# A change to a kernel

A Trainium2 kernel in raw Bass. Each change is traced through the code before it is run; then its result is given, and at the end why.

## The inputs

From the reference program:

~~~python
D_MODEL = 1024
BATCH = 1
SEQ = 256
DEPTH = 2
HEAD_DIM = 64
A_HEADS = 8
B_HEADS = 4
C_HEADS = 4
A_WIDTH = A_HEADS * HEAD_DIM
B_WIDTH = B_HEADS * HEAD_DIM
C_WIDTH = C_HEADS * HEAD_DIM
MIX_WIDTH = A_WIDTH + B_WIDTH + C_WIDTH
MOBA_BLOCK = 256
MOBA_TOPK = 3
MOBA_QCHUNK = 128
RET_CHUNK = 256
MLSTM_CHUNK = 128
PAD_MULT = 256
CONV_K = 4
RMS_EPS = 1e-6
HEAD_NORM_EPS = 1e-5
ROPE_BASE = 10000.0
SPLIT_SIZES = [A_WIDTH] * 4 + [B_WIDTH] * 4 + [C_WIDTH] * 5 + [C_HEADS, C_HEADS]
N_IN = sum(SPLIT_SIZES)
CTX_LEN = 256
GRID_W = 64
NA_HEADS = 6
NA_WIN_H = 8
NA_WIN_W = 16
NA_QBLK_W = 16
NA_KBLK_W = NA_QBLK_W + NA_WIN_W
SW_HEADS = 6
SW_KV_HEADS = 2
SW_WINDOW = 128
SW_BLOCK = 128
CONV_DIM = 256
CONV_WIDTH = 31
D_FF = 2816
EPS = 1e-6
NEG_INF = -1e30
N_BRANCH = 3
N_MOD = 9
A_DIM = NA_HEADS * HEAD_DIM
B_Q_DIM = SW_HEADS * HEAD_DIM
B_KV_DIM = SW_KV_HEADS * HEAD_DIM
IN_DIM = 3 * A_DIM + B_Q_DIM + 2 * B_KV_DIM + 2 * CONV_DIM + N_BRANCH * D_MODEL
def setup_inputs(seed=0):
    out = dict(first_inputs(seed))
    for name, value in second_inputs(seed + 1).items():
        if name != "x":
            out[name + "_2"] = value
    return out
def setup_inputs(seed=0):
    import zlib
    import numpy as np
    out = dict(_drawn_inputs(seed))
    spreads = {}
    factors = {'conv_b': 4.732,
     'ret_norm_w': 5.351,
     'mlstm_norm_w': 6.667,
     'b_gate_2': 8.0,
     'na_rpb_2': 8.0,
     'sw_sink_2': 8.0,
     'conv_dw_b_2': 6.837,
     'conv_ln_g_2': 3.577,
     'conv_ln_b_2': 8.0}
    for name, (base, spread) in spreads.items():
        noise = np.random.default_rng([zlib.crc32(name.encode()), seed]).standard_normal(out[name].shape)
        drawn = base * np.exp(spread * noise) if base else spread * noise
        out[name] = __import__('jax').numpy.asarray(drawn.astype(out[name].dtype))
    for name, factor in factors.items():
        out[name] = (out[name] * factor).astype(out[name].dtype)
    return out
~~~

## The kernel

This version passes the check below. Parts that the changes do not touch are left out, as marked.

~~~python
import concourse.bass as bass
from concourse import mybir
DEPTH = 2
D = 1024
# ... lines 5 to 11 stand in the diff
         (7, X_), (8, X_), (9, X_))
class Unit:
    def __init__(self, src, mode, buf, stage, kb, first, last):
        self.src, self.mode, self.buf, self.stage, self.kb = src, mode, buf, stage, kb
        self.first, self.last = first, last
        self.kt = src[3]
        self.cols = sum(b - a for a, b in src[4])
# ... lines 19 to 23 left out
        self.kind, self.l, self.i, self.bank, self.before, self.c0, self.n = kind, l, i, bank, before, c0, n
        self.halves = range(c0 // 256, (c0 + n + 255) // 256)
        self.cols = slice(c0, c0 + n)
def mix(**steps):
    out = []
    for name, n in steps.items():
        if name == "D":
            n *= 2
        out += [((2 * i + 1) / (2 * n), name) for i in range(n)]
    return [name for _, name in sorted(out, key=lambda x: x[0])]
def plan():
    U, S, T, order = [], [], [], []
    in_bank, ropes, att = {}, {}, {}
    turn = [0]
    def tile(kind, l, i, n, bank=None, c0=0):
# ... lines 39 to 44 left out
    def unit(src, mode, buf, stage, kb=0, first=True, last=True):
        U.append(Unit(src, mode, buf, stage, kb, first, last))
        return len(U) - 1
    def passes(units, halves):
        for c0, n in halves:
            for u, kind, l, i in units:
                S.append(Step(u, c0, n, [tile(kind, l, i, n, c0=c0)]))
    BOTH = ((256, 256), (0, 256))
    def feat(w, l, c0, nt, kind, buf, stage, n, i0=0, halves=None):
        us = [(unit((w, l, 0, 8, ((c0 + 128 * i, c0 + 128 * i + 128),)), "f", buf, stage), kind, l, i0 + i) for i in range(nt)]
# ... lines 55 to 59 left out
    def tokm(w, l, cols, kts, kind, buf, stage, nq, banks=None):
        ts = [tile(kind, l, q, sum(b - a for a, b in cols), banks and banks[q]) for q in range(nq)]
        k = 0
        for kt in kts:
            S.append(Step(unit((w, l, k, kt, cols), "t", buf, stage, k, k == 0, k + kt == 8), 0, nq, ts))
            k += kt
    def pairs(w, l, k0, kt, kind, buf, stage, kb, n, i0=0, nu=4):
# ... lines 67 to 88 stand in the diff
                    att[l, j - 2] = T[tile("att", l, j - 2, 256)]
            return ["A"] * n
        feat("w_in", l, 1536, 2, "silu", "H1", l, 256, 8)
        order += mix(D=2, M=2) + heads(0, 1)
        feat("w_in", l, 1792, 2, "silu", "H1", l, 256, 10)
# ... lines 94 to 107 stand in the diff
    BORDER += ["D", "H", "N", "N", "D", "N", "V"]
    BORDER += ["D", "N", "N", "S", "N", "H", "D", "N"]
    BORDER += ["D", "N", "N", "S", "D", "V", "N", "N"]
    BORDER += ["D", "N", "V", "D", "N", "N"]
# ... lines 112 to 128 stand in the diff
                passes([x], ((0, n),))
# ... lines 130 to 136 stand in the diff
        w = "w_in_2"
        def qa(tiles, halves):
            passes([(unit((w, l, 0, 8, ((128 * i, 128 * i + 128),)), "f", "H", norm), "qa", l, i) for i in tiles], halves)
# ... lines 140 to 188 left out
        feat("w_out_2", l, 0, 8 - HELD, "wo", "M", l, nq)
        us = [(unit(("w_out_2", l, 0, 8, ((128 * i, 128 * i + 128),)), "f", "M", l), "wo", l, i) for i in range(8 - HELD, 8)]
        passes(us, BOTH)
# ... lines 192 to 199 stand in the diff
    order += mixer(1, True, 7) + NORM
    order += ffn(5, 1, "2", 256, 0, 0, 0) + NORM
# ... lines 202 to 205 left out
        S[e].closes = True
# ... lines 207 to 211 left out
    out, n, by_hand, lag, norm = [], dict(D=0, V=0, H=0, S=0), False, 0, 0
# ... lines 213 to 238 left out
    order = out + ["V"] * (len(S) - n["V"])
# ... lines 240 to 243 left out
    def inc(self, *name):
        self.n += 1
        self.value[name] = self.n
        return self.sem, 1
    def same(self, *name):
        self.value[name] = self.n
    def at(self, *name):
        if not self.sealed:
            return self.sem, 0
        return self.sem, self.value[name]
# ... lines 254 to 256 left out
    def wait_ge(self, sem, value):
        if value > self.had.get(sem.name, 0):
            self.e.wait_ge(sem, value)
            self.had[sem.name] = value
class Counting:
    def then_inc(self, *a):
        return self
# ... lines 264 to 267 left out
def program(nc, t, out):
# ... lines 269 to 273 left out
    U, S, T, order, ROPE, ATT = plan()
    NU = len(U)
    sb = lambda n, s, d=f32: nc.alloc_sbuf_tensor(n, s, d)
# ... lines 277 to 280 left out
    CST = sb("CST", [128, 5 * 128 + 64])
    IDN, TRI, ROT, CAU, CAT = (CST[:, 128 * i:128 * i + 128] for i in range(5))
# ... lines 283 to 286 left out
    SM = sb("SM", [128, 112])
    MR = sb("MR", [128, 2, 16])
# ... lines 289 to 291 left out
    K = 1024
    def at(name, off, shape, d=f32):
        return nc.alloc_sbuf_tensor_at(name, shape, d, offset=R0 + int(off * K))
# ... lines 295 to 300 left out
    SQ = at("SQ", 132.5, [128, 2, 512])
# ... lines 302 to 337 stand in the diff
    V2 = at("V2", 64, [128, 4, 512])
# ... lines 339 to 341 left out
    CV = at("CV", 108.5, [128, 2, 512])
# ... lines 343 to 345 left out
    UT = at("UT", 98, [128, 3, 512])
    RT2 = at("RT2", 96, [128, 256])
    ACC = at("ACC", 32, [128, 8, 512])
    LT = at("LT", 48, [128, 2, 512])
# ... lines 350 to 354 left out
    PS = [nc.alloc_psum_tensor(f"PS{i}", [128, 512], f32) for i in range(8)]
# ... lines 356 to 359 left out
    pd, ad, vd, gd = (signal(f"dense_{e}") for e in ("pe", "act", "dve", "pool"))
    pn, an, vn, gn = (signal(f"norm_{e}") for e in ("pe", "act", "dve", "pool"))
    pm, am, vm, gm = (signal(f"mlstm_{e}") for e in ("pe", "act", "dve", "pool"))
    pr, ar, vr, gr = (signal(f"ret_{e}") for e in ("pe", "act", "dve", "pool"))
    pa, aa, va = (signal(f"att1_{e}") for e in ("pe", "act", "dve"))
    pb, ab, vb = (signal(f"att2_{e}") for e in ("pe", "act", "dve"))
    pl, al, vl, gl = (signal(f"ln_{e}") for e in ("pe", "act", "dve", "pool"))
# ... lines 367 to 372 left out
    d_cst, d_x2, d_cs2, d_one, d_rpb, d_bm, d_cb, d_out = (
# ... lines 374 to 381 left out
    def half(x, h):
# ... lines 383 to 390 stand in the diff
    m8 = lambda i: MA[:, 16 + 8 * i:24 + 8 * i].rearrange("p (a b) -> p a b", b=4)
    LS, T1, T2, BB, RR, UU, NU_, WI, EM, DN = (m8(i) for i in range(10))
# ... lines 393 to 398 stand in the diff
    def keys2(x):
        return (2, 2) if x >= 2 else (0, 4)
    def tensor_program(e):
        q = Waits(e)
        def mm(o, l, r, start=True, stop=True):
            return e.matmul(o, l, r, start=start, stop=stop)
# ... lines 405 to 418 left out
        def operand(un, k, halves):
            l, kk = un.stage, un.kb + k
# ... lines 421 to 423 left out
            if un.buf == "H":
                for s in halves:
                    q.wait_ge(*vn.at("h", l, kk, s))
# ... lines 427 to 433 stand in the diff
                    q.wait_ge(*va.at("y", l, kk))
                elif kk < 6:
                    q.wait_ge(*vr.at("y", l, kk - 4))
# ... lines 437 to 448 left out
        def dense():
            for x in S:
# ... lines 451 to 454 left out
                for y, (j, k) in enumerate(todo):
# ... lines 456 to 483 left out
                    elif un.last:
                        i.then_inc(*pd.inc("t", d))
# ... lines 486 to 493 stand in the diff
                    mm(P[:, i:i + 1], SS[:, c], ONE[:, 0:1], True, False)
# ... lines 495 to 506 left out
        def mlstm():
            P = PS[3]
            for l in range(DEPTH):
# ... lines 510 to 515 left out
                for c in range(2):
# ... lines 517 to 526 left out
                    for o in range(2):
# ... lines 528 to 533 left out
                        else:
# ... lines 535 to 542 stand in the diff
                    for h in range(4):
                        i = e.transpose(P[:, 128 * h:128 * h + 128], MI[:, 1, 128 * h:128 * h + 128], IDN)
                    i.then_inc(*pm.inc("tp", l, c))
# ... lines 546 to 549 left out
                    i.then_inc(*pm.inc("pv", l, c))
                    yield
# ... lines 552 to 558 stand in the diff
                        for h in range(4):
                            o = P[64 * (h % 2):64 * (h % 2) + 64, 256 + 65 * (h // 2):256 + 65 * (h // 2) + 65]
                            i = mm(o, KT[:, 64 * h:64 * h + 64], VC[:, 0, h, 0:65])
                        i.then_inc(*pm.inc("st", l))
                        yield
                    else:
                        q.wait_ge(*vm.at("state", l))
                        for o in range(2):
# ... lines 567 to 573 stand in the diff
                    yield
                for _ in range(5):
# ... lines 576 to 585 left out
        def retention():
            PO = PS[7]
            for l in range(DEPTH):
                for i in range(4):
                    P = PS[4 + i % 2]
# ... lines 591 to 597 stand in the diff
                        P = PS[4 + h % 2]
# ... lines 599 to 605 stand in the diff
                        g = h - 1
# ... lines 607 to 610 left out
                        S = PR[:, g % 2, :]
# ... lines 612 to 626 left out
        def attention1():
            for l in range(DEPTH):
                for i in range(6):
# ... lines 630 to 642 left out
                    if i < 4:
                        if i:
                            q.wait_ge(*aa.at("exp", l, i - 1, 1, 1))
                        else:
                            q.wait_ge(*vr.at("yt", l, 1))
                        q.wait_ge(*ad.at("pj", l, i))
# ... lines 649 to 656 stand in the diff
                        for a in range(2):
# ... lines 658 to 664 left out
        def attention2():
# ... lines 666 to 748 left out
        return dict(D=dense(), N=norm(), M=mlstm(), T=retention(), A=attention1(), B=attention2(), P=rope(), L=lnorm())
    def scalar_program(e):
        q = Waits(e)
        def af(o, i, f, scale=1.0, bias=0.0, acc=None):
            if acc is None:
                return e.activation(o, i, f, bias=bias, scale=scale)
            return e.activation(o, i, f, bias=bias, scale=scale, accum_out=acc)
        def square(j, i, halves):
            c = slice(256 * halves[0], 256 * halves[-1] + 256)
            o = SS[:, c] if i == 0 else SQ[:, i % 2, c]
            if i >= 3:
                for s in halves:
                    q.wait_ge(*gn.at("ss", j, i - 2, s))
            af(o, X[:, i, c], ACT.Square).then_inc(*an.inc("sq", j, i, halves[0]))
            an.same("sq", j, i, halves[-1])
# ... lines 764 to 769 left out
        def casts():
            for u in range(NU):
                high(u)
                yield
        def evictions():
            silu = [0]
            for e_ in S:
                un = U[e_.u]
                for d in e_.tiles if un.last else ():
# ... lines 779 to 788 left out
                    elif x.kind == "cobv":
                        q.wait_ge(*pd.at("t", d))
                        af(CO[:, i, :], P[:, 0:256], ACT.Tanh, scale=0.5).then_inc(*ad.inc("co", l, i))
                        af(VB[:, i, :], P[:, 256:512], ACT.Copy).then_inc(*ad.inc("ev", d))
# ... lines 793 to 799 stand in the diff
                        silu[0] += 1
                        q.wait_ge(*pd.at("t", d))
# ... lines 802 to 808 left out
                    elif x.kind == "ga":
                        q.wait_ge(*pd.at("t", d))
                        if i >= 2:
                            for s in x.halves:
                                q.wait_ge(*vd.at("gl", un.stage - 3, i - 2, s))
                        af(FT[:, i % 2, x.cols], P[:, 0:n], ACT.Tanh, scale=0.5).then_inc(*ad.inc("ga", d))
# ... lines 815 to 821 stand in the diff
                        ad.same("qa", l, i)
                    elif x.kind == "v2":
                        q.wait_ge(*pd.at("t", d))
# ... lines 825 to 852 left out
                    elif x.kind == "o0":
                        q.wait_ge(*vd.at("ev", d))
                        square(1 + l, i, (X_,))
                    elif x.kind in ("dn2", "wo"):
# ... lines 857 to 867 stand in the diff
                        if j and not s:
# ... lines 869 to 872 left out
                    q.wait_ge(d_cst, 32)
# ... lines 874 to 879 stand in the diff
                        continue
# ... lines 881 to 888 left out
        def mlstm():
# ... lines 890 to 896 stand in the diff
                q.wait_ge(*am.at("g2", l))
                q.wait_ge(*vk.at("one"))
                af(T1, T2, ACT.Ln, bias=ONE[:, 0:1]).then_inc(*am.inc("g3", l))
# ... lines 900 to 937 left out
        def retention():
            for l in range(DEPTH):
                for _ in range(15):
                    yield
                for i in range(2):
                    q.wait_ge(*vr.at("yt", l, i))
                    af(YH1[:, 4 + i, :], RT[:, :], ACT.Copy).then_inc(*ar.inc("yh", l, i))
                    yield
# ... lines 946 to 1007 left out
        def lnorm():
            for l in range(DEPTH):
                nt = 2 if l == DEPTH - 1 else 4
                for x in range(nt):
                    yield
                    yield
                    for i in range(2):
                        V = LT[:, 1, 256 + 128 * i:384 + 128 * i]
                        q.wait_ge(*vl.at("u", l, x, i))
                        af(V, LT[:, 1, 128 * i:128 * i + 128], ACT.Tanh, scale=0.5).then_inc(*al.inc("t", l, x, i))
                        q.wait_ge(*vl.at("v", l, x, i))
                        af(YH2[:, 6 + i, 128 * x:128 * x + 128], V, ACT.Copy, scale=0.5).then_inc(*al.inc("yh", l, x, i))
                    yield
        def ada():
            for l in range(DEPTH):
                q.wait_ge(d_cb, 16 * (l + 1))
                af(AR[:, :, :], CB[:, :, :], ACT.Tanh, scale=0.5).then_inc(*aw.inc("cb", l))
# ... lines 1025 to 1031 stand in the diff
            return e.tensor_tensor(out=o, in0=a, in1=b, op=op)
        def ts(o, a, s1, s2, op0, op1):
# ... lines 1034 to 1036 left out
        def stt(o, a, s, b, op0, op1, acc=None):
            if acc is None:
                return e.scalar_tensor_tensor(out=o, in0=a, scalar=s, in1=b, op0=op0, op1=op1)
            return e.scalar_tensor_tensor(out=o, in0=a, scalar=s, in1=b, op0=op0, op1=op1, accum_out=acc)
# ... lines 1041 to 1055 left out
        def evictions():
            silu = [0]
            for e_ in S:
                un = U[e_.u]
                for d in e_.tiles if un.last else ():
# ... lines 1061 to 1066 left out
                    elif x.kind == "cobv":
                        q.wait_ge(*ad.at("co", l, i))
                        ts(CO[:, i, :], CO[:, i, :], 0.5, 0.5, ALU.mult, ALU.add).then_inc(*vd.inc("co", l, i))
                    elif x.kind == "silu":
# ... lines 1071 to 1077 stand in the diff
                        q.wait_ge(*pd.at("t", d))
                        tt(X[:, i, 0:256], P[:, 0:256], X[:, i, 0:256], ALU.add).then_inc(*vd.inc("ev", d))
# ... lines 1080 to 1084 left out
                    elif x.kind == "ga":
                        f, F = un.stage - 3, FT[:, i % 2, x.cols]
# ... lines 1087 to 1090 left out
                    elif x.kind == "gb":
                        f, F = un.stage - 3, FT[:, i % 2, x.cols]
                        q.wait_ge(*pd.at("t", d))
                        for s in x.halves:
                            q.wait_ge(*vd.at("ga", f, i, s))
# ... lines 1096 to 1102 stand in the diff
                        m = 5 if x.kind == "wo" else 2 if un.stage[0] % 3 == 0 else 8
                        q.wait_ge(*pd.at("t", d))
# ... lines 1105 to 1116 left out
                    elif x.kind == "ub":
                        V = UT[:, 2, 0:n]
# ... lines 1119 to 1139 left out
                if un.last and T[e_.tiles[0]].kind == "ob2":
                    for d in e_.tiles:
                        l, i, n = T[d].l, T[d].i, T[d].n
                        q.wait_ge(*ad.at("mh", l, i))
                        stt(ML[:, i, 0:n], ACC[:, i, 0:n], 0.5, MH[:, i, 0:n].bitcast(f32), ALU.mult, ALU.subtract).then_inc(
                            *vd.inc("m", l, i))
# ... lines 1146 to 1152 stand in the diff
                if j == 0:
                    q.wait_ge(d_cst, 32)
# ... lines 1155 to 1163 left out
                if j in (2, 9):
                    for k in range(8):
                        y, g = (X[:, k, 0:256], vec("final_norm_w", k)) if j == 2 else (OUT[:, k, :], vec("final_g", k))
                        stt(y, X[:, k, 0:256], g, P[:, 0:256], ALU.mult, ALU.mult).then_inc(*vn.inc("x", j, k))
# ... lines 1168 to 1173 stand in the diff
                    q.wait_ge(*an.at("h", j, k, s))
                    if j < 2:
                        tt(L[:, k, c], N_[:, k % nb, c], H[:, k, c].bitcast(f32), ALU.subtract).then_inc(
# ... lines 1177 to 1194 left out
        def head_norm(x, sig, l, src, dst, ready):
            S, A, V, R = HN[:, x, 0:48], HN[:, x, 48:64], HN[:, x, 64:72], HN[:, x, 72:80]
# ... lines 1197 to 1217 left out
        def mlstm():
# ... lines 1219 to 1225 stand in the diff
                        ts(SM[:, 34:36], vec("mlstm_norm_w", 2 * l, 2), 0.5, None, ALU.mult, None).then_inc(*vm.inc("nw", l))
# ... lines 1227 to 1334 left out
                for i in range(2):
                    V = TM1[:, i, 256:512]
# ... lines 1337 to 1343 stand in the diff
        def retention():
            PO = PS[7]
            for l in range(DEPTH):
# ... lines 1347 to 1353 stand in the diff
                    tt(RT[:, :], P[:, 0:256], CS1[:, 1, :], ALU.mult).then_inc(*vr.inc("rt", l, i))
                    tt(A, A, CS1[:, 0, :], ALU.mult).then_inc(*vr.inc("rc", l, i))
# ... lines 1356 to 1368 left out
                for i in range(2):
                    q.wait_ge(*pr.at("y", l, i))
                    q.wait_ge(*vd.at("pj", l, 16 + i))
# ... lines 1372 to 1378 stand in the diff
                    yield
        def attention1():
            for l in range(DEPTH):
                for i in range(6):
# ... lines 1383 to 1394 left out
                    if o >= 0:
                        q.wait_ge(*pa.at("v", l, o))
                        q.wait_ge(*vd.at("pj", l, 8 + o))
                        if o:
# ... lines 1399 to 1405 stand in the diff
                        for a in range(2):
                            P = PS[4 + 3 * a][:, 0:384]
                            stt(P, ALI[:, :], 2.0 ** -(2 * i + a + 1), P, ALU.mult, ALU.add).then_inc(*va.inc("b", l, i, a))
# ... lines 1409 to 1417 left out
        def attention2():
# ... lines 1419 to 1536 left out
        def ada():
            for l in range(DEPTH):
# ... lines 1539 to 1541 left out
                for i in range(9):
                    both = l == 0 or i < 5
                    M = MR[:, i % 2, :]
                    for k in range(8):
# ... lines 1546 to 1551 left out
                        A = AR[:, y % 2, :]
# ... lines 1553 to 1559 stand in the diff
                            for s in range(2 if both else 1):
                                z = tt(MOD[:, l, i, :, s], M[:, s:16:2], vec("b_ada", 72 * l + 8 * i, 8), ALU.add)
# ... lines 1562 to 1575 left out
        def misc():
            yield
            for l in range(DEPTH):
                n = 256 if l == DEPTH - 1 else 512
                e.memset(HP[:, :, :, :], 0.0).then_inc(*vk.inc("hp0", l))
                ts(ST2[:, 216:240], vec("b_gate", 24 * l, 24), 0.5, None, ALU.mult, None).then_inc(*vk.inc("hb", l))
                ts(SM[:, 56:62], vec("sink", 6 * l, 6), -1.0, None, ALU.mult, None)
                q.wait_ge(d_bm, 16 * 24 * (l + 1))
                for x in range(2):
                    v = BM[:, x, :, :].rearrange("p h (y x) -> p (h y) x", x=64)
                    lim = bass.AP(tensor=WIN.tensor, offset=WIN.offset, ap=[list(WIN.ap[0]), [0, 24], [1, 64]])
                    z = tt(v, v, lim, ALU.min)
                z.then_inc(*vk.inc("bm", l))
                yield
        return dict(S=splits(), N=norm(), M=mlstm(), T=retention(), A=attention1(), B=attention2(), P=rope(), C=conv(),
                    L=lnorm(), E=ada(), K=misc(), V=evictions())
    def pool_program(e):
        q = Waits(e)
        def tt(o, a, b, op):
            return e.tensor_tensor(out=o, in0=a, in1=b, op=op)
        def add(j, i, halves):
            if not 1 <= i <= 5:
                return
            c = slice(256 * halves[0], 256 * halves[-1] + 256)
            for s in halves:
                q.wait_ge(*an.at("sq", j, i, s))
                if i > 1:
                    q.wait_ge(*gn.at("ss", j, i - 1, s))
            tt(SS[:, c], SS[:, c], SQ[:, i % 2, c], ALU.add).then_inc(*gn.inc("ss", j, i, halves[0]))
            gn.same("ss", j, i, halves[-1])
        def evictions():
            for e_ in S:
                un = U[e_.u]
                for d in e_.tiles if un.last else ():
                    x = T[d]
                    l, i, n = x.l, x.i, x.n
                    if x.kind in ("ob1", "ob2"):
                        br = int(x.kind[2])
                        q.wait_ge(*vd.at("ob", l, br, i))
                        if br == 2:
                            q.wait_ge(*gd.at("acc", l, 1, i))
                        tt(ACC[:, i, 0:n], ACC[:, i, 0:n], MT[:, i % 2, 0:n], ALU.add).then_inc(*gd.inc("acc", l, br, i))
                    elif x.kind == "o0":
                        add(1 + l, i, (X_,))
                    elif x.kind == "wo":
                        add(5 + 3 * l, i, x.halves)
# ... lines 1622 to 1631 stand in the diff
                q.wait_ge(*vn.at("v", j, s))
                tt(SM[:, 8 + o:10 + o], SM[:, o:o + 2], MHALF[:, 0:2], ALU.pow).then_inc(*gn.inc("pow", j, s))
                for _ in range(10):
                    yield
        def mlstm():
            for l in range(DEPTH):
                for _ in range(27):
                    yield
                q.wait_ge(*vm.at("var", l))
                tt(HN[:, 1, 72:80], HN[:, 1, 64:72], MHALF[:, 0:8], ALU.pow).then_inc(*gm.inc("pow", l))
                for _ in range(5):
                    yield
        def retention():
            for l in range(DEPTH):
                for _ in range(12):
                    yield
                q.wait_ge(*vr.at("var", l))
                tt(HN[:, 0, 72:80], HN[:, 0, 64:72], MHALF[:, 0:8], ALU.pow).then_inc(*gr.inc("pow", l))
                for _ in range(5):
                    yield
        def lnorm():
            for l in range(DEPTH):
                for x in range(2 if l == DEPTH - 1 else 4):
                    q.wait_ge(*vl.at("var", l, x))
                    tt(SM[:, 24:25], SM[:, 16:17], MHALF[:, 0:1], ALU.pow).then_inc(*gl.inc("pow", l, x))
                    yield
                    yield
                    yield
        def ada():
            def load(y):
                l, x = divmod(y, 72)
                if x >= 2:
                    q.wait_ge(*vw.at("w", l, x - 2))
                else:
                    q.wait_ge(*vw.at("cb", l))
                e.dma_start(AR[:, y % 2, :], t["w_adaT"][l, x, :, :]).then_inc(adw[y % 2], 16)
            for l in range(DEPTH):
                if l:
                    q.wait_ge(*vn.at("h", 5, 7, 0))
                src = bass.AP(tensor=t["cc"].tensor, offset=0, ap=[[0, 128], [1024, 2], [1, 1024]])
                e.dma_start(CB[:, :, :], src).then_inc(d_cb, 16)
                yield
                load(72 * l)
                for x in range(72):
                    if x < 71:
                        load(72 * l + x + 1)
                    yield
        def misc():
# ... lines 1680 to 1687 left out
            for l in range(DEPTH):
                q.wait_ge(d_rpb, 32)
                q.wait_ge(*vn.at("h", 4 + 3 * l, 0, 0))
                for r in range(4):
                    for h in range(6):
                        src = bass.AP(tensor=scr.tensor, offset=(l * 64) * 2790 + 465 * h + (7 - r) * 31 + 15,
                                      ap=[[2789, 64], [31, 4], [1, 64]])
# ... lines 1695 to 1701 stand in the diff
            e.dma_start(X[:, 4 * x:4 * x + 4, 0:256], t["xT"].rearrange("(k p) n -> p k n", p=128)[:, 4 * x:4 * x + 4, :]).then_inc(
# ... lines 1703 to 1805 left out
        name, l, k0, kt, cols = un.src
# ... lines 1807 to 1822 left out
~~~

## The check

Each version is built for the chip and then run in the instruction-level simulator with its race detector on. The run must end, and the outputs must be finite and agree with the reference within bounds. A version can fail by a data race, a semaphore race, a deadlock, NaN or inf, wrong values, a read of memory that it has not written, or a refusal by the build. The simulator fills memory that was never written with NaN and refuses most reads of bytes that still belong to an earlier tile.

## Change 1, to the kernel above

~~~diff
--- before.py
+++ after.py
@@ -5,7 +5,7 @@
 NR = 5
 NS = 3
 HELD = 3
-PARTS = ((0, 6), (6, 8), (14, 8))
+PARTS = {f: ((0, 8), (8, 6), (14, 8)) if f == 0 else ((0, 6), (6, 8), (14, 8)) for f in (0, 2, 3, 5)}
 DENSE_BANKS = (0, 1, 2)
 X_, C_ = 0, 1
 NORMS = ((0, X_), (1, X_), (3, C_), (2, X_), (3, X_), (4, C_), (4, X_), (5, C_), (5, X_), (6, C_), (6, X_), (7, C_),
@@ -67,22 +67,26 @@
         for i in range(i0, i0 + 2 * nu, 2):
             S.append(Step(unit((w, l, k0, kt, ((128 * i, 128 * i + 256),)), "f", buf, stage, kb), 0, n,
                           [tile(kind, l, i, n), tile(kind, l, i + 1, n)]))
+    def hidden(f, l, name, j0, nj):
+        us = []
+        for j in range(j0, j0 + nj):
+            us += [(f"w_ffn{name}_gu_2", 128 * j, "ga", j), (f"w_ffn{name}_gu_2", 2816 + 128 * j, "gb", j)]
+        return [(unit((w, l, 0, 8, ((c, c + 128),)), "f", "H", 3 + f), kind, l, j) for w, c, kind, j in us]
     NORM = ["N"] * 10
     for l in range(DEPTH):
         order += ["0"] + (NORM if l else ["S", "S", "N", "H", "H"] + NORM[1:])
         feat("w_in", l, 3072, 4, "cp", "H1", l, 256)
         tokm("w_in", l, ((3584, 3840), (4352, 4360)), (3, 3, 2), "vcg", "H1", l, 2)
         order += mix(D=7)
-        if l == 0:
-            order += ["K"]
+        order += ["Q"] if l else ["K"]
         feat("w_in", l, 2048, 4, "pj", "H1", l, 256, 12)
         tokm("w_in", l, ((3840, 4096), (2560, 2816)), (2, 2, 2, 2), "cobv", "H1", l, 2)
-        order += mix(D=8, M=8, E=5)
+        order += mix(D=8, M=8, E=6)
         feat("w_in", l, 2816, 2, "silu", "H1", l, 256, 16)
         order += mix(D=2, M=2, T=2)
         feat("w_in", l, 0, 8, "pj", "H1", l, 256, 0)
         tokm("w_in", l, ((1024, 1536),), (2, 2, 2, 2), "va", "H1", l, 2)
-        order += mix(D=12, M=14, T=15, E=6)
+        order += mix(D=12, M=14, T=15, E=7)
         def heads(i, n):
             for j in range(i, i + n):
                 if j >= 2:
@@ -94,14 +98,39 @@
         order += mix(D=2, M=2) + heads(1, 1)
         feat("w_in", l, 4096, 2, "silu", "H1", l, 256, 18)
         order += mix(D=2, M=2) + ["M", "M"] + heads(2, 1)
-        pairs("w_out", l, 4, 4, "o1", "Y1", l, 4, 256, 0, 2)
-        order += mix(D=1, E=1) + heads(3, 1) + mix(D=1)
-        order += heads(4, 1)
-        pairs("w_out", l, 4, 4, "o1", "Y1", l, 4, 256, 4, 2)
-        order += mix(D=2, E=1) + heads(5, 1)
-        pairs("w_out", l, 0, 4, "o0", "Y1", l, 0, 256)
-        order += mix(D=4, N=10) if l else mix(D=4)
-    order += NORM
+        if l == 0:
+            pairs("w_out", l, 4, 4, "o1", "Y1", l, 4, 256, 0, 2)
+            order += mix(D=1) + heads(3, 1) + mix(D=1)
+            order += heads(4, 1)
+            pairs("w_out", l, 4, 4, "o1", "Y1", l, 4, 256, 4, 2)
+            order += mix(D=2) + heads(5, 1)
+            pairs("w_out", l, 0, 4, "o0", "Y1", l, 0, 256)
+            order += mix(D=4)
+    def ctx(n):
+        passes([first.pop(0) for _ in range(n)], BOTH[:1])
+    pairs("w_out", 1, 4, 4, "o1", "Y1", 1, 4, 256, 0, 1)
+    order += ["D", "D", "N"]
+    pairs("w_out", 1, 4, 4, "o1", "Y1", 1, 4, 256, 2, 1)
+    order += ["D", "D", "N"] + heads(3, 1)
+    pairs("w_out", 1, 4, 4, "o1", "Y1", 1, 4, 256, 4, 2)
+    order += ["D", "N", "N", "D", "N", "N", "D", "N", "N", "D", "N", "N"] + heads(4, 1)
+    first = hidden(0, 0, "1", *PARTS[0][0][:1], 4 // 2)
+    ctx(2)
+    order += ["D"] * 4 + heads(5, 1)
+    ctx(2)
+    order += ["D"] * 4
+    pairs("w_out", 1, 0, 4, "o0", "Y1", 1, 0, 256)
+    order += mix(D=4) + ["1"]
+    first = hidden(0, 0, "1", 2, PARTS[0][0][1] - 2)
+    ctx(12)
+    order += ["D", "D", "N"]
+    order += ["D", "D", "N"]
+    order += ["D", "N", "N", "D", "N", "N"] * 2
+    order += ["D", "D"]
+    order += ["D", "D", "N"]
+    order += ["D", "D", "N"]
+    order += ["D", "N", "D", "N"] + ["D", "N", "D", "N", "N"] * 2
+    order += ["D"] * 4
     BORDER = ["("]
     BORDER += ["D", "V", "N", "D", "N", "V"]
     BORDER += ["D", "H", "N", "N", "D", "S", "N", "V"]
@@ -112,17 +141,15 @@
     BORDER += ["D", "V", "N", "D"] + [")"] + ["D"] * 4
     def ffn(f, l, name, n, w, before, after):
         halves = BOTH if n == 512 else None
-        for h, (j0, nj) in enumerate(PARTS):
-            first = HELD if halves and h == 0 else 0
-            us = []
-            for j in range(j0, j0 + nj):
-                us += [(f"w_ffn{name}_gu_2", 128 * j, "ga", j), (f"w_ffn{name}_gu_2", 2816 + 128 * j, "gb", j)]
-            us = [(unit((w_, l, 0, 8, ((c, c + 128),)), "f", "H", 3 + f), kind, l, j) for w_, c, kind, j in us]
+        alone = 2 * PARTS[0][0][1] if f == 0 else 0
+        for h, (j0, nj) in enumerate(PARTS[f]):
+            first = HELD if halves and h == 0 and f else 0
+            us = hidden(f, l, name, j0, nj)
             if first:
                 passes(us[:first], halves)
             for x in us[first:]:
-                passes([x], ((0, n),))
-            held = HELD if halves and h == len(PARTS) - 1 else 0
+                passes([x], ((0, 256 if alone and h == 0 else n),))
+            held = HELD if halves and h == len(PARTS[f]) - 1 else 0
             us = [(unit((f"w_ffn{name}_down_2", l, j0, nj, ((128 * m, 128 * m + 128),)), "f", "G", (f, h)), f"dn{h}", l, m)
                   for m in range(8)]
             for x in us[:8 - held]:
@@ -130,7 +157,9 @@
             if held:
                 passes(us[8 - held:], halves)
         nd = 44 + 24
-        return mix(D=nd - before - after, E=w) if w else mix(D=nd - before - after)
+        out = mix(D=alone) if alone else []
+        nd -= before + after + alone
+        return out + (mix(D=nd, E=w) if w else mix(D=nd))
     def mixer(l, last, norm):
         out = []
         nq = 256 if last else 512
@@ -192,8 +221,7 @@
         return out + mix(D=8 - HELD)
     nw = 72 + 1 - 26
     B = ["D", "D"] * HELD
-    order += ["1"] + B + NORM + B
-    order += ffn(0, 0, "1", 512, nw, HELD, HELD) + B + BORDER
+    order += ffn(0, 0, "1", 512, nw, 0, HELD) + B + BORDER
     order += mixer(0, False, 4) + B + BORDER
     order += ffn(2, 0, "2", 512, 73, HELD, HELD) + B + BORDER
     order += ffn(3, 1, "1", 512, 0, HELD, HELD) + B + BORDER
@@ -302,36 +330,38 @@
     DG = at("DG", 136.5, [128, 4, 128])
     GH = at("GH", 32, [128, 8, 512], f32r)
     GL = at("GL", 48, [128, 8, 512], f32r)
-    FT = at("FT", 64, [128, 2, 512])
+    FT = at("FT", 122, [128, 2, 512])
     CB = at("CB", 106, [128, 2, 1024])
     AR = at("AR", 114, [128, 2, 1024])
-    JK = at("JK", 81.5, [128, 1024], mybir.dt.bfloat16)
-    PJ = at("PJ", 16, [128, 24, 256])
-    VA = at("VA", 40, [128, 2, 512])
-    VB = at("VB", 44, [128, 2, 256])
-    VC = at("VC", 46, [128, 2, 4, 66])
-    CO = at("CO", 48.25, [128, 2, 256])
-    YH1 = at("YH1", 50.25, [128, 8, 256], f32r)
-    YL1 = at("YL1", 58.25, [128, 8, 256], f32r)
-    DT = at("DT", 66.25, [128, 4, 384])
-    ALI = at("ALI", 72.25, [128, 384])
-    CS1 = at("CS1", 74.25, [128, 2, 256])
-    CP = at("CP", 76.25, [128, 4, 260])
-    ST1 = at("ST1", 80.5, [128, 256])
-    P1 = at("P1", 92.5, [128, 2, 384])
-    PT1 = at("PT1", 83.5, [128, 2, 384])
-    TM1 = at("TM1", 87.5, [128, 2, 512])
-    RT = at("RT", 91.5, [128, 256])
-    PR = at("PR", 92.5, [128, 2, 384])
-    YT = at("YT", 92.5, [128, 512])
-    HC = at("HC", 95.5, [128, 512])
-    MA = at("MA", 97.5, [128, 192])
-    NU1 = at("NU1", 98.25, [128, 264])
+    JK = at("JK", 64, [128, 1024], mybir.dt.bfloat16)
+    VB = at("VB", 16, [128, 2, 256])
+    VC = at("VC", 18, [128, 2, 4, 66])
+    CO = at("CO", 20.25, [128, 2, 256])
+    DT = at("DT", 22.25, [128, 4, 384])
+    CP = at("CP", 28.25, [128, 4, 260])
+    TM1 = at("TM1", 32.5, [128, 2, 512])
+    CS1 = at("CS1", 36.5, [128, 2, 256])
+    HC = at("HC", 38.5, [128, 512])
+    MA = at("MA", 40.5, [128, 192])
+    NU1 = at("NU1", 41.25, [128, 264])
+    MJ = at("MJ", 42.5, [128, 2, 512])
+    MK = at("MK", 46.5, [128, 386])
+    HN = at("HN", 48.25, [128, 2, 80])
+    JK1 = at("JK1", 49, [128, 1024], mybir.dt.bfloat16)
+    NT1 = at("NT1", 42.5, [128, 4, 256])
+    PJB = at("PJB", 52, [128, 12, 256])
+    PJA = at("PJA", 64, [128, 12, 256])
+    YH1 = at("YH1", 76, [128, 8, 256], f32r)
+    YL1 = at("YL1", 84, [128, 8, 256], f32r)
+    VA = at("VA", 92, [128, 2, 512])
+    PT1 = at("PT1", 96, [128, 2, 384])
+    P1 = at("P1", 99, [128, 2, 384])
+    PR = at("PR", 99, [128, 2, 384])
+    YT = at("YT", 99, [128, 512])
+    RT = at("RT", 102, [128, 256])
+    ALI = at("ALI", 103, [128, 384])
+    ST1 = at("ST1", 104.5, [128, 256])
     MI = at("MI", 122, [128, 2, 512])
-    MJ = at("MJ", 99.5, [128, 2, 512])
-    MK = at("MK", 103.5, [128, 386])
-    HN = at("HN", 105.25, [128, 2, 80])
-    NT1 = at("NT1", 99.5, [128, 4, 256])
     QA = at("QA", 32, [128, 6, 512])
     BM = at("BM", 44, [128, 2, 6, 256])
     QB = at("QB", 56, [128, 4, 512])
@@ -383,8 +413,8 @@
         return x[64 * (h % 2):64 * (h % 2) + 64]
     def heads(x, w):
         return x.rearrange("p (h d) -> p h d", d=w)
-    def slot(j):
-        return j - max(j0 for j0, _ in PARTS if j0 <= j)
+    def slot(f, j):
+        return j - max(j0 for j0, _ in PARTS[f] if j0 <= j)
     SHIFT = {3: 0, 4: 3, 5: 6, 6: 0, 7: 3, 8: 6}
     IF = MA[:, 0:16].rearrange("p (a b) -> p a b", b=8)
     F_, I_ = IF[:, :, 4:8], IF[:, :, 0:4]
@@ -393,6 +423,11 @@
     BL, MS, WS, MX, RHO = (m8(10 + i)[:, 0, :] for i in range(5))
     NUM = NU1[:, 0:260].rearrange("p (h d) -> p h d", d=65)
     SC0, KT, STT = MI, MK[:, 0:256], MK
+    def norm_bank(j, s):
+        return 3 if (j, s) == (3, C_) else 6 + s
+    LAST1 = max(u for u in range(NU) if U[u].buf == "H1")
+    def pj(i):
+        return PJA[:, i, :] if i < 12 else PJB[:, i - 12, :]
     ROWS1 = (slice(0, 128), slice(128, 384))
     def jobs2(l):
         return [(p, x) for p in range(3) for x in range(2 if l == DEPTH - 1 else 4)]
@@ -427,7 +462,7 @@
                 return HH[:, kk, :], HL[:, kk, :]
             if un.buf == "G":
                 for s in halves:
-                    q.wait_ge(*vd.at("gl", l[0], PARTS[l[1]][0] + kk, s))
+                    q.wait_ge(*vd.at("gl", l[0], PARTS[l[0]][l[1]][0] + kk, s))
                 return GH[:, kk, :], GL[:, kk, :]
             if un.buf == "Y1":
                 if kk < 4:
@@ -486,8 +521,10 @@
                 yield
         def norm():
             for j, s in NORMS:
-                P = PS[6 + s]
+                P = PS[norm_bank(j, s)]
                 q.wait_ge(*vk.at("one"))
+                if (j, s) == (3, C_):
+                    q.wait_ge(*vm.at("yt", 1, 1))
                 for i in range(2):
                     c = slice(256 * s + 128 * i, 256 * s + 128 * i + 128)
                     q.wait_ge(*gn.at("ss", j, 5, s))
@@ -535,8 +572,8 @@
                             q.wait_ge(*pm.at("sc", l, c, 0))
                         for x in range(2):
                             i = mm(P[:, 256 * o + 128 * x:256 * o + 128 * x + 128],
-                                   half(PJ, o)[:, 20 + x, 128 * c:128 * c + 128],
-                                   half(PJ, o)[:, 22 + x, 128 * c:128 * c + 128])
+                                   half(PJB, o)[:, 8 + x, 128 * c:128 * c + 128],
+                                   half(PJB, o)[:, 10 + x, 128 * c:128 * c + 128])
                         i.then_inc(*pm.inc("sc", l, c, o))
                     yield
                     q.wait_ge(*vm.at("sw", l, c, 1))
@@ -552,7 +589,7 @@
                     q.wait_ge(*vm.at("num", l, c))
                     if c == 0:
                         for x in range(2):
-                            i = e.transpose(P[:, 128 * x:128 * x + 128], PJ[:, 22 + x, 0:128], IDN)
+                            i = e.transpose(P[:, 128 * x:128 * x + 128], PJB[:, 10 + x, 0:128], IDN)
                         i.then_inc(*pm.inc("kt", l))
                         yield
                         q.wait_ge(*vm.at("kx", l))
@@ -567,7 +604,7 @@
                             if o:
                                 q.wait_ge(*pm.at("in", l, 0))
                             for x in range(2):
-                                i = mm(P[:, 256 * o + 65 * x:256 * o + 65 * x + 65], half(PJ, o)[:, 20 + x, 128:256],
+                                i = mm(P[:, 256 * o + 65 * x:256 * o + 65 * x + 65], half(PJB, o)[:, 8 + x, 128:256],
                                        half(MK, o)[:, 256 + 65 * x:256 + 65 * x + 65])
                             i.then_inc(*pm.inc("in", l, o))
                         yield
@@ -591,7 +628,7 @@
                     q.wait_ge(*ad.at("pj", l, 12 + i))
                     if i >= 2:
                         q.wait_ge(*vr.at("rt", l, i - 2))
-                    mm(P[:, 0:256], ROT, PJ[:, 12 + i, :]).then_inc(*pr.inc("ro", l, i))
+                    mm(P[:, 0:256], ROT, PJB[:, i, :]).then_inc(*pr.inc("ro", l, i))
                     yield
                 for h in range(5):
                     if h < 4:
@@ -599,7 +636,7 @@
                         q.wait_ge(*vr.at("ro", l, 3))
                         if h >= 2:
                             q.wait_ge(*vr.at("sc", l, h - 2))
-                        kk, qq = half(PJ, h)[:, 14 + h // 2, :], half(PJ, h)[:, 12 + h // 2, :]
+                        kk, qq = half(PJB, h)[:, 2 + h // 2, :], half(PJB, h)[:, h // 2, :]
                         mm(P[:, 0:256], kk[:, 0:128], qq[:, 0:256])
                         mm(P[:, 256:384], kk[:, 128:256], qq[:, 128:256]).then_inc(*pr.inc("sc", l, h))
                     if h > 0:
@@ -649,8 +686,8 @@
                         q.wait_ge(*ad.at("pj", l, 4 + i))
                         for x in range(2):
                             for a in range(2):
-                                z = mm(PS[4 + 3 * a][:, ROWS1[x]], half(PJ, a)[:, i, 128 * x:128 * x + 128],
-                                       half(PJ, a)[:, 4 + i, 0:128 * (x + 1)])
+                                z = mm(PS[4 + 3 * a][:, ROWS1[x]], half(PJA, a)[:, i, 128 * x:128 * x + 128],
+                                       half(PJA, a)[:, 4 + i, 0:128 * (x + 1)])
                         z.then_inc(*pa.inc("s", l, i))
                     j = i - 1
                     if 0 <= j < 4:
@@ -793,7 +830,7 @@
                         ad.same("vb", l, i)
                     elif x.kind == "pj":
                         q.wait_ge(*pd.at("t", d))
-                        af(PJ[:, i, :], P[:, 0:n], ACT.Copy, scale=0.125 if i < 4 else 1.0).then_inc(*ad.inc("ev", d))
+                        af(pj(i), P[:, 0:n], ACT.Copy, scale=0.125 if i < 4 else 1.0).then_inc(*ad.inc("ev", d))
                         ad.same("pj", l, i)
                     elif x.kind == "silu":
                         s = silu[0]
@@ -815,7 +852,7 @@
                     elif x.kind == "gb":
                         f = un.stage - 3
                         q.wait_ge(*vd.at("gb", d))
-                        af(GH[:, slot(i), x.cols], FT[:, i % 2, x.cols], ACT.Copy).then_inc(*ad.inc("gh", d))
+                        af(GH[:, slot(f, i), x.cols], FT[:, i % 2, x.cols], ACT.Copy).then_inc(*ad.inc("gh", d))
                     elif x.kind == "qa":
                         q.wait_ge(*pd.at("t", d))
                         af(QA[:, i, x.cols], P[:, 0:n], ACT.Copy, scale=0.125 if i < 3 else 1.0).then_inc(*ad.inc("ev", d))
@@ -857,11 +894,14 @@
                         q.wait_ge(*vd.at("ev", d))
                         square({("wo", 0): 5, ("wo", 1): 8}.get((x.kind, l)) or un.stage[0] + 4, i, x.halves)
                 yield
+        def ctx():
+            q.wait_ge(d_x2, 16)
+            for i in range(8):
+                square(3, i, (C_,))
+            yield
         def norm():
             for j, s in NORMS:
-                if j in (0, 3):
-                    if s:
-                        q.wait_ge(d_x2, 16)
+                if j in (0, 3) and s == X_:
                     for i in range(8):
                         if j == 0 and i % 4 == 0:
                             q.wait_ge(d_x[i // 4], 16)
@@ -874,6 +914,8 @@
                 yield
                 H = H1H if j < 2 else HH
                 c = slice(256 * s, 256 * s + 256)
+                if (j, s) == (3, C_):
+                    q.wait_ge(*pd.at("u", LAST1))
                 for k in range(8):
                     if j in (2, 9):
                         yield
@@ -890,7 +932,7 @@
             for l in range(DEPTH):
                 for i in range(4):
                     q.wait_ge(*vm.at("c", l, i, 3))
-                    af(CP[:, i, 3:259], PJ[:, 20 + i, :], ACT.Tanh).then_inc(*am.inc("t", l, i))
+                    af(CP[:, i, 3:259], PJB[:, 8 + i, :], ACT.Tanh).then_inc(*am.inc("t", l, i))
                     yield
                 q.wait_ge(*vm.at("g1", l))
                 af(T2, T1, ACT.Exp, scale=-1.0).then_inc(*am.inc("g2", l))
@@ -1025,7 +1067,7 @@
                 yield
                 for _ in range(72):
                     yield
-        return dict(H=casts(), N=norm(), M=mlstm(), T=retention(), A=attention1(), B=attention2(), L=lnorm(), E=ada(), V=evictions())
+        return dict(H=casts(), Q=ctx(), N=norm(), M=mlstm(), T=retention(), A=attention1(), B=attention2(), L=lnorm(), E=ada(), V=evictions())
     def vector_program(e):
         q = Waits(e)
         def tt(o, a, b, op):
@@ -1071,7 +1113,7 @@
                         s = silu[0]
                         silu[0] += 1
                         q.wait_ge(*ad.at("tanh", d))
-                        stt(PJ[:, i, :], TM1[:, s % 2, 0:n], 1.0, P[:, 0:n], ALU.add, ALU.mult).then_inc(*vd.inc("ev", d))
+                        stt(pj(i), TM1[:, s % 2, 0:n], 1.0, P[:, 0:n], ALU.add, ALU.mult).then_inc(*vd.inc("ev", d))
                         vd.same("silu", s)
                         vd.same("pj", l, i)
                     elif x.kind == "o1":
@@ -1096,7 +1138,7 @@
                         stt(F, F, 0.5, P[:, 0:n], ALU.mult, ALU.mult).then_inc(*vd.inc("ev", d))
                         vd.same("gb", d)
                         q.wait_ge(*ad.at("gh", d))
-                        tt(GL[:, slot(i), x.cols], F, GH[:, slot(i), x.cols].bitcast(f32), ALU.subtract).then_inc(
+                        tt(GL[:, slot(f, i), x.cols], F, GH[:, slot(f, i), x.cols].bitcast(f32), ALU.subtract).then_inc(
                             *vd.inc("gl", f, i, x.halves[0]))
                         vd.same("gl", f, i, x.halves[-1])
                     elif x.kind in ("dn0", "dn1", "dn2", "wo"):
@@ -1146,7 +1188,7 @@
                 yield
         def norm():
             for j, s in NORMS:
-                P, o = PS[6 + s], 2 * s
+                P, o = PS[norm_bank(j, s)], 2 * s
                 q.wait_ge(*pn.at("ms", j, s))
                 ts(SM[:, o:o + 2], P[:, 0:2], 1.0 / D, 1e-6, ALU.mult, ALU.add).then_inc(*vn.inc("v", j, s))
                 q.wait_ge(*gn.at("pow", j, s))
@@ -1168,6 +1210,8 @@
                         yield
                     continue
                 H, L, N_ = (H1H, H1L, NT1) if j < 2 else (HH, HL, NT)
+                if (j, s) == (3, C_):
+                    q.wait_ge(*pm.at("y", 1, 1))
                 nb = 4 if j < 2 else 2
                 l = (j - 3) // 3
                 def rest(k):
@@ -1219,7 +1263,7 @@
             P = PS[3]
             for l in range(DEPTH):
                 for i in range(4):
-                    A = PJ[:, 20 + i, :]
+                    A = PJB[:, 8 + i, :]
                     if i == 0:
                         ts(SM[:, 36:52], vec("conv_w", 16 * l, 16), 0.5, None, ALU.mult, None).then_inc(*vm.inc("hw", l))
                         ts(SM[:, 52:56], vec("conv_b", 4 * l, 4), 0.5, None, ALU.mult, None).then_inc(*vm.inc("hb", l))
@@ -1337,7 +1381,7 @@
                     q.wait_ge(*pm.at("y", l, i))
                     q.wait_ge(*vd.at("pj", l, 18 + i))
                     q.wait_ge(*vm.at("nw", l))
-                    stt(V, PJ[:, 18 + i, :], SM[:, 34 + i:35 + i], P[:, 0:256], ALU.mult, ALU.mult).then_inc(*vm.inc("yt", l, i))
+                    stt(V, PJB[:, 6 + i, :], SM[:, 34 + i:35 + i], P[:, 0:256], ALU.mult, ALU.mult).then_inc(*vm.inc("yt", l, i))
                     q.wait_ge(*am.at("yh", l, i))
                     tt(YL1[:, 6 + i, :], V, YH1[:, 6 + i, :].bitcast(f32), ALU.subtract).then_inc(*vm.inc("y", l, i))
                     yield
@@ -1347,7 +1391,7 @@
                 q.wait_ge(d_one, 48)
                 ts(SM[:, 32:34], vec("ret_norm_w", 2 * l, 2), 0.5, None, ALU.mult, None).then_inc(*vr.inc("nw", l))
                 for i in range(4):
-                    P, A = PS[4 + i % 2], PJ[:, 12 + i, :]
+                    P, A = PS[4 + i % 2], PJB[:, i, :]
                     q.wait_ge(*pr.at("ro", l, i))
                     if i:
                         q.wait_ge(*vr.at("ro", l, i - 1))
@@ -1372,7 +1416,7 @@
                     q.wait_ge(*vr.at("nw", l))
                     if i:
                         q.wait_ge(*vr.at("y", l, 0))
-                    stt(RT[:, :], PJ[:, 16 + i, :], SM[:, 32 + i:33 + i], PS[4 + i][:, 0:256], ALU.mult, ALU.mult).then_inc(
+                    stt(RT[:, :], PJB[:, 4 + i, :], SM[:, 32 + i:33 + i], PS[4 + i][:, 0:256], ALU.mult, ALU.mult).then_inc(
                         *vr.inc("yt", l, i))
                     q.wait_ge(*ar.at("yh", l, i))
                     tt(YL1[:, 4 + i, :], RT[:, :], YH1[:, 4 + i, :].bitcast(f32), ALU.subtract).then_inc(*vr.inc("y", l, i))
@@ -1399,7 +1443,7 @@
                             q.wait_ge(*va.at("y", l, o - 1))
                         else:
                             q.wait_ge(*vr.at("y", l, 1))
-                        stt(RT[:, :], PJ[:, 8 + o, :], 0.5, PS[ATT[l, o].bank][:, 0:256], ALU.mult, ALU.mult).then_inc(
+                        stt(RT[:, :], PJA[:, 8 + o, :], 0.5, PS[ATT[l, o].bank][:, 0:256], ALU.mult, ALU.mult).then_inc(
                             *va.inc("yt", l, o))
                     if i < 4:
                         q.wait_ge(*pa.at("s", l, i))
@@ -1553,7 +1597,7 @@
                         if x:
                             q.wait_ge(*vw.at("w", l, x - 1))
                         if both:
-                            stt(JK[:, :], A, 0.5, CB[:, 1, :], ALU.mult, ALU.mult, M[:, 2 * k + 1:2 * k + 2])
+                            stt((JK1 if l == 0 and x < 25 else JK)[:, :], A, 0.5, CB[:, 1, :], ALU.mult, ALU.mult, M[:, 2 * k + 1:2 * k + 2])
                         stt(A, A, 0.5, CB[:, 0, :], ALU.mult, ALU.mult, M[:, 2 * k:2 * k + 1]).then_inc(*vw.inc("w", l, x))
                         if k == 7:
                             q.wait_ge(*vw.at("w", l, x))
@@ -1622,10 +1666,14 @@
                     elif x.kind == "dn2":
                         add(un.stage[0] + 4, i, x.halves)
                 yield
+        def ctx():
+            for i in range(1, 6):
+                add(3, i, (C_,))
+            yield
         def norm():
             q.wait_ge(*vk.at("one"))
             for j, s in NORMS:
-                if j in (0, 3):
+                if j in (0, 3) and s == X_:
                     for i in range(1, 6):
                         add(j, i, (s,))
                 o = 2 * s
@@ -1695,7 +1743,7 @@
                         p0 = 64 * (r % 2)
                         e.dma_start(BM[p0:p0 + 64, r // 2, h, :].rearrange("p (y x) -> p y x", x=64), src).then_inc(d_bm, 16)
                 yield
-        return dict(V=evictions(), N=norm(), M=mlstm(), T=retention(), L=lnorm(), E=ada(), K=misc())
+        return dict(V=evictions(), Q=ctx(), N=norm(), M=mlstm(), T=retention(), L=lnorm(), E=ada(), K=misc())
     def sync_program(e):
         q = Waits(e)
         for x in range(2):
~~~

### Trace

1. Hunks in order.
- PARTS: a dict per f; f=0 splits 8,6,8.
- `hidden`: factored out of ffn.
- Order: "Q" at l=1; E steps 5,6 become 6,7, and two `E=1` go.
- Layer-1 tail: the norm (3,C_) and context-half passes of ffn0 run among w_out and heads 3 to 5; "1" follows o0.
- ffn: `alone`=16 units run 256 columns for f=0, h=0.
- `"1" + B + NORM + B` removed.
- SBUF map: FT 64→122, JK→64, JK1 new, PJ split into PJA (64) and PJB (52), the layer-1 buffers moved.
- `slot(f, j)`, `norm_bank` (PS[3] for (3,C_)), LAST1, `pj`.
- PE norm: new wait `vm("yt",1,1)`.
- PJ renames on PE, ACT and DVE.
- ACT and Pool `ctx()`: squares and adds for (3,C_) move out of `norm`.
- ACT norm waits `pd("u",LAST1)`; DVE norm waits `pm("y",1,1)`.
- ada junk output: JK1 for l=0, x<25.

2. Renames. Old index minus 12 for PJB: 20+x→8+x, 22+x→10+x, 12+i→i, 14+h//2→2+h//2, 18+i→6+i, 16+i→4+i. PJA keeps i, 4+i, 8+o, at most 11. The largest PJB index is 8+3=11 <12. The eviction writers go through `pj(i)` with the same split. Every index maps.

3. Map in KiB. VB 16–18, VC 18–20.06, CO 20.25–22.25, DT 22.25–28.25, CP 28.25–32.31, TM1 32.5–36.5, CS1 –38.5, HC –40.5, MA –41.25, NU1 –42.28, MJ/NT1 42.5–46.5, MK –48.01, HN 48.25–48.875, JK1 49–51, PJB 52–64, PJA 64–76, YH1 –84, YL1 –92, VA –96, PT1 –99, P1/PR/YT 99–102, RT –103, ALI –104.5, ST1 –105.5, CB from 106. No new overlap inside the layer-1 set. The layer-1 buffers live in the tail (PJA, YH1, YL1, VA, PT1, P1, RT, ALI, ST1) all lie above 64, clear of GH 32–48 and GL 48–64. FT 122–126 aliases MI.

4. Step counts. E tokens: before (5+6+1+1)×2=26, now (6+7)×2=26, matching `72+1-26`. Token 1 loads CB, so x runs 0..24 in the first program; those write JK1, and x≥25 writes JK at 64–66, inside PJA, from ffn onward. Tail D tokens: 2+2+4 for 4 pair steps, 4+4 for 4 ctx steps, 8 for o0, then 3+3... counted as 2+2+4+2+2+2+2+4+4=24 for 12 ctx steps. N tokens: 1+1+8=10 for (3,C_); then 1+1+8=10 for (2,X_) and 1+1+2+6=10 for (3,X_), the NORMS order. ffn0: 16 alone + (68−3−16)=49, plus 3 held. Steps are 44+24−3=65=16+49. Counts agree.

5. Units for ffn0 part 0: context passes use j 0..1 then 2..7 at columns 256:512; ffn creates them anew for columns 0:256. `gl` names (0,j,1) and (0,j,0) are each raised once. dn0 has nj=8 and waits `gl(0,kk,s)` for both halves; slots 0..7 fit GH. Part 1 maps j 8..13 to slots 0..5. ACT's `gl(i-2,s)` wait covers the same half of FT. Closed.

6. "Q": SS and SQ. At Q, ACT writes `SS[:, 256:512]` and `SQ[:, i%2, 256:512]`, Pool adds i=1..5, and squares 6, 7 stay in SQ until the PE norm reads them in the tail. In between, norm (1,X_) has passed and o0 squares of layer 1 write columns 0:256 only. Waits `ss(3,i-2,1)` and `sq(3,i,1)` alternate and resolve. SQ is 132.5–136.5, outside the moved map. No clash printed.

7. PS[3] for the norm. The last mLSTM read is DVE `stt(V, PJB…, P[:, 0:256])` raising `vm yt(1,1)`; PE waits on that, and earlier DVE readers precede it on the queue. ACT mLSTM reads precede through the chain to y. Closed for the first PE write. No later PS[3] writer is printed before attention2.

8. HH/HL writes for (3,C_). HH is not printed; the wait on LAST1 indicates aliasing with H1H. LAST1 is the final silu unit (index 19). Whether `pd("u",u)` is raised for it lies in omitted lines. ACT's wait orders its HH writes; DVE's HL write follows `an("h",j,k,s)`. The region 16–32 (VB, VC, CO, DT, CP), if it holds HL: VB and DT readers in retention end before `vr yt(1,1)`, awaited by PE at head 0. DVE waits `pm y(1,1)`, which lies later on PE than retention's matmuls; the Trainium skill, PSUM page, states that matmuls complete in program order. CP is written by ACT Tanh and read by DVE early in the chain. The offsets of HL and NT are left out.

9. FT over MI, GH over the mLSTM buffers. First ga eviction on ACT writes FT[:,0,256:512] after `pd t`, which follows `vn h(3,kk,1)`, itself after DVE's `pm y(1,1)`: MI readers are done. GH[:,0,256:512] is 33–34 KiB, TM1[0]; slot 1 is 35–36, the V of `TM1[:,1,…]` at 35.5–36.5. Its last reader is DVE `tt(YL1…V…)`, issued before the DVE norm and gb ops that ACT's write waits on. GL slots 0,1 (49–50, 51–52) touch JK1, written on DVE long before. Slots 2..7 overlay PJB, read earlier by DVE and PE in the same chain. Closed by transitive waits.

10. The move of "1". It stays after o0 but now follows four ctx passes. If it is a barrier or a load for the second program, the early passes must not depend on it; those lines are omitted. Weights stream by unit index, so `U` order matches step order: `hidden` builds 4 units before the o0 units, consumed in that order, then 12.

11. JK at 64–66 over PJA[0:2]. First write is ada x=25 in ffn, on DVE, after DVE has consumed head 5 results that follow the PE score reads of PJA. Later JK overlaps V2 (64–72) in the mixer; E tokens occur only in ffn0 and ffn2. V2 is rewritten by ACT after PE waits on DVE norm signals, which follow the JK writes. FT formerly sat there, with a similar chain. JK1→JK1 same-engine writes are spaced by the `vw w(x-1)` wait.

12. MOD for norm 3: shift and scale rows 0,1 need x≤15, finished by token 17, inside layer 1's first E batch (tokens 14–19). Written before the read.

13. FT at 122–126 against AR 114–122 and CB 106–114: adjacent, disjoint. PSUM dense banks during the tail rotate with `att` tiles through the existing `before` chain, omitted.

14. Weighing. No printed line shows a certain fault. The riskiest new accesses are the early (3,C_) norm writes and the FT/GH overlay on mLSTM memory, closed by `pd("u",LAST1)`, `pm("y",1,1)` and `vm("yt",1,1)`. Residual risk is a race in unseen offsets (NT, HL) or around "1". The forecast is a pass.

Verdict before the run: it passes the check (chance of passing: 62 in 100).

### Result

The version passed the check. It also gave the right result on a Trainium2 chip.

## Why change 1 passed

A near version failed with a data race:

~~~text
RaceCondition: Single-core race (core 0)
WRITE(JK1_76) without proper synchronization with prior op READ(GL_58) which is PE instruction #2881, but this WRITE is only synchronized with PE instructions through #2879.
Prior Instruction I-13028 :  PE Matmult out=[dt.float32@PS0_set:[[512, 128], [1, 512]]] in=[dt.float32r@GL_58_set:[[4096, 128], [1, 512]], dt.float32r@WH_set+1024:[[3072, 128], [1, 128]]] start_tensor_calc=False stop_tensor_calc=False tile_size=(128, 128) tile_position=(0, 0) 
[cut]
~~~

From that version to this one:

~~~diff
--- before.py
+++ after.py
@@ -1598,5 +1598,5 @@
                             q.wait_ge(*vw.at("w", l, x - 1))
                         if both:
-                            stt((JK1 if l == 0 and x < 26 else JK)[:, :], A, 0.5, CB[:, 1, :], ALU.mult, ALU.mult, M[:, 2 * k + 1:2 * k + 2])
+                            stt((JK1 if l == 0 and x < 25 else JK)[:, :], A, 0.5, CB[:, 1, :], ALU.mult, ALU.mult, M[:, 2 * k + 1:2 * k + 2])
                         stt(A, A, 0.5, CB[:, 0, :], ALU.mult, ALU.mult, M[:, 2 * k:2 * k + 1]).then_inc(*vw.inc("w", l, x))
                         if k == 7:
~~~

The tightest place is JK1, the junk output of ada. It lies at 49–51 KiB (1024 bf16 per partition), inside GL at 48–64. The change puts JK1 there, and PE reads GL in the ffn0 down matmuls, so JK1 may be written only before the FFN starts.

The order holds (6+7)×2 = 26 E tokens ahead of the FFN. The first loads CB and the other 25 run x = 0..24. So `x < 25` ends JK1 at the last of them. The step x = 25 is the first of the 47 E tokens in ffn0, placed after the 16 `alone` units, and it writes JK at 64–66, just past GL.

With `x < 26` that step wrote JK1 over GL. The message names this pair: WRITE(JK1_76) against READ(GL_58), PE #2881, a 512-column Matmult, likely a dn0 step; the write was synchronized only through #2879. The only printed wait before the write is `vw.at("w", l, x - 1)`, a DVE signal.

The rule comes from the message and from the Trainium skill, "Trainium Architecture — The Big Picture": engines are ordered only by semaphores. On a chip the write could corrupt GL under the matmul (not run).

The trace in hindsight. The forecast was right. Step 4 decided it: 26 E tokens, x 0..24 on JK1, x≥25 on JK. Step 9 saw JK1 overlap GL, but step 14 did not rank this bound among the risks.

True: step 4, "Steps are 44+24−3=65": the f=0 call makes 16+8+12+8+16+5 = 65 steps plus 6 held passes; the total stands, and "3+3..." is a dropped start before the correct count of 24. False: step 6 puts the o0 squares of layer 1 between Q and the PE read of norm (3,C_); in the printed order they come after that norm's ten N tokens. Step 9, "GL slots 0,1 … touch JK1": of the halves 49–50 and 51–52 only the first does; slot 1 meets JK1 at 50–51. Step 11, "E tokens occur only in ffn0 and ffn2": 26 come earlier.

Steps 8, 10, 11 (JK over V2) and 13 rested on left-out lines or guesses; the pass shows no race there.

To carry over. When a scratch output switches buffer at an index bound because its bytes are later reused, count the schedule tokens to find the last index that runs before the new owner's first use, including any token spent on setup, and compare it with the bound.
